# A change to a kernel

A Trainium2 kernel in Tile. Each change is traced through the code before it is run; then its result is given, and at the end why.

## The inputs

From the reference program:

~~~python
D_MODEL = 1024
BATCH = 1
SEQ = 2048
DEPTH = 2
DEC_BATCH = 8
DEC_SEQ = 4
PAST_LEN = 2048
PAGE_SIZE = 128
N_EVEN = (DEPTH + 1) // 2
N_ODD = DEPTH // 2
A_HEADS = 4
A_HEAD_DIM = D_MODEL // 8
A_WIDTH = A_HEADS * A_HEAD_DIM
B_HEADS = 4
B_HEAD_DIM = D_MODEL // 8
B_WIDTH = B_HEADS * B_HEAD_DIM
C_HEADS = 4
C_KEY_WIDTH = D_MODEL // 2
C_VAL_WIDTH = D_MODEL
C_KEY_DIM = C_KEY_WIDTH // C_HEADS
C_VAL_DIM = C_VAL_WIDTH // C_HEADS
C_GATE_RANK = 16
GLA_GATE_NORMALIZER = 16.0
CHUNK = 64
Q_BLOCK = 128
EVEN_IN = 4 * A_WIDTH + 4 * B_WIDTH + B_HEADS
ODD_IN = 2 * C_KEY_WIDTH + 2 * C_VAL_WIDTH + C_GATE_RANK
EPS = 1e-6
kernel_name = 'hgrn2_fox_gla_hybrid_step'
_drawn_inputs = setup_inputs
def setup_inputs(seed: int = 0) -> dict:
    key = jax.random.key(seed)
    ks = jax.random.split(key, 24)
    n_pages = PAST_LEN // PAGE_SIZE
    n_used = DEC_BATCH * n_pages
    n_pool = n_used + (n_used + 3) // 4
    nrm = jax.random.normal
    page_table = jax.random.permutation(ks[0], n_pool)[:n_used].reshape(DEC_BATCH, n_pages).astype(jnp.int32)
    return {
        'x_prompt': nrm(ks[1], (BATCH, SEQ, D_MODEL), jnp.float32),
        'x_sample': nrm(ks[2], (DEC_BATCH, DEC_SEQ, D_MODEL), jnp.float32),
        'cache_fox_k': nrm(ks[3], (N_EVEN, n_pool, PAGE_SIZE, B_HEADS, B_HEAD_DIM), jnp.float32),
        'cache_fox_v': nrm(ks[4], (N_EVEN, n_pool, PAGE_SIZE, B_HEADS, B_HEAD_DIM), jnp.float32),
        'cache_fox_logf': jax.nn.log_sigmoid(8.0 + 0.5 * nrm(ks[5], (N_EVEN, n_pool, PAGE_SIZE, B_HEADS), jnp.float32)),
        'state_hgrn': 0.5 * nrm(ks[6], (N_EVEN, DEC_BATCH, A_HEADS, A_HEAD_DIM, A_HEAD_DIM), jnp.float32),
        'state_gla': nrm(ks[7], (N_ODD, DEC_BATCH, C_HEADS, C_KEY_DIM, C_VAL_DIM), jnp.float32),
        'page_table': page_table,
        'norm_even': 1.0 + 0.1 * nrm(ks[8], (N_EVEN, D_MODEL), jnp.float32),
        'w_in_even': nrm(ks[9], (N_EVEN, D_MODEL, EVEN_IN), jnp.float32) * D_MODEL ** -0.5,
        'b_fox_f': 4.0 + 0.5 * nrm(ks[10], (N_EVEN, B_HEADS), jnp.float32),
        'lb_logits': 0.5 * nrm(ks[11], (N_EVEN + 1, A_WIDTH), jnp.float32),
        'hgrn_gain': 1.0 + 0.1 * nrm(ks[12], (N_EVEN, A_WIDTH), jnp.float32),
        'w_out_even': nrm(ks[13], (N_EVEN, A_WIDTH + B_WIDTH, D_MODEL), jnp.float32) * (A_WIDTH + B_WIDTH) ** -0.5,
        'norm_odd': 1.0 + 0.1 * nrm(ks[14], (N_ODD, D_MODEL), jnp.float32),
        'w_in_odd': nrm(ks[15], (N_ODD, D_MODEL, ODD_IN), jnp.float32) * D_MODEL ** -0.5,
        'w_gla_gate': nrm(ks[16], (N_ODD, C_GATE_RANK, C_KEY_WIDTH), jnp.float32) * C_GATE_RANK ** -0.5,
        'b_gla_gate': 0.1 * nrm(ks[17], (N_ODD, C_KEY_WIDTH), jnp.float32),
        'gla_gain': 1.0 + 0.1 * nrm(ks[18], (N_ODD, C_VAL_WIDTH), jnp.float32),
        'w_out_odd': nrm(ks[19], (N_ODD, C_VAL_WIDTH, D_MODEL), jnp.float32) * C_VAL_WIDTH ** -0.5,
        'final_norm': 1.0 + 0.1 * nrm(ks[20], (D_MODEL,), jnp.float32),
    }
def setup_inputs(seed=0):
    import zlib
    import numpy as np
    out = dict(_drawn_inputs(seed))
    spreads = {}
    factors = {'cache_fox_k': 3.876, 'cache_fox_v': 3.029, 'cache_fox_logf': 59.444}
    for name, (base, spread) in spreads.items():
        noise = np.random.default_rng([zlib.crc32(name.encode()), seed]).standard_normal(out[name].shape)
        drawn = base * np.exp(spread * noise) if base else spread * noise
        out[name] = __import__('jax').numpy.asarray(drawn.astype(out[name].dtype))
    for name, factor in factors.items():
        out[name] = (out[name] * factor).astype(out[name].dtype)
    return out
~~~

## The kernel

This version passes the check below. Parts that the changes do not touch are left out, as marked.

~~~python
from contextlib import ExitStack
import concourse.bass as bass
import concourse.tile as tile
from concourse import mybir
from concourse._compat import with_exitstack
from concourse.masks import make_identity
F32 = mybir.dt.float32
F32R = mybir.dt.float32r
BF16 = mybir.dt.bfloat16
I32 = mybir.dt.int32
I8 = mybir.dt.int8
AF = mybir.ActivationFunctionType
# ... lines 13 to 15 left out
P = 128
D = 1024
KT = D // P
T = 2048
HALF = 1024
DB, DS = 8, 4
TS = DB * DS
NTOK = T + TS
NPG = 16
NH = 4
EPS = 1e-6
WU = 272
LAG_N = 1
ASK = 1
# ... lines 30 to 38 stand in the diff
LIN3_A = 30000.0
# ... lines 40 to 46 stand in the diff
SCALE = 128.0 ** -0.5
LEVELS = (1, 2, 4, 8, 16, 32, 64)
def as32(ap):
    return ap.bitcast(F32)
# ... lines 51 to 65 left out
    for _ in g:
        pass
class Parts(tuple):
    def __new__(cls, both):
        self = super().__new__(cls, (both[:, 0], both[:, 1]))
        self.both = both
        return self
class Kern:
# ... lines 74 to 76 left out
        self.loaded = {}
    def consts(self):
        nc, i = self.nc, self.i
        cp = self.ctx.enter_context(self.tc.tile_pool(name="const", bufs=1))
# ... lines 81 to 86 left out
        self.ident = cp.tile([P, P], F32, name="ident")
# ... lines 88 to 193 left out
        t = pool.tile(shape, F32, tag="rs_t", name=f"rst_{nm}")
        nc.vector.tensor_scalar(t, ss, 1.0 / n, EPS, ALU.mult, ALU.add)
        r = pool.tile(shape, F32, tag="rs_r", name=f"rsr_{nm}")
        nc.gpsimd.tensor_tensor(r, t, self.mhalf[: shape[0]].to_broadcast(shape), ALU.pow)
        return r
    def norm_groups(self, pool, pps, act, hf, get_tile, gain, tags=("gr", "o")):
        nc = self.nc
        tiles = self.ttiles(hf)
        def mk(grp):
            xs = []
            def prep():
                for c0, n in grp:
                    xt = get_tile(c0, n)
                    sq = pool.tile([P, D], BF16, tag="th", name=f"nsq{c0}")
                    ss = pool.tile([P, 1], F32, tag="nss", name=f"nss{c0}")
# ... lines 209 to 212 left out
            def turn():
                c0 = grp[0][0]
                if grp[-1][0] == HALF:
                    self.sam = None
                for k in range(KT):
                    ps = pps.tile([P, 512], F32, tag=tags[k % 2], name=f"nt{c0}_{k}")
                    w = 0
                    for (_, n), xn in zip(grp, xs):
                        nc.tensor.transpose(ps[:, w : w + n], xn[:n, k * P : (k + 1) * P], self.ident[:n, :n])
                        w += n
                    self.split_evac(ps[:, :w], act[0][:, k, c0 : c0 + w], act[1][:, k, c0 : c0 + w],
                                    gain[:, k : k + 1])
# ... lines 225 to 227 left out
    def handover(groups, first, last=iter(())):
        for t in range(len(groups) + 3):
# ... lines 230 to 237 left out
            if t >= 3:
                c = next(first, None)
# ... lines 240 to 242 left out
        yield from first
    def split_evac(self, ps, hi, lo, scale):
        nc = self.nc
        self.last_a = nc.scalar.activation(hi, ps, AF.Copy, scale=scale)
        self.last_v = nc.vector.scalar_tensor_tensor(lo, ps, scale, as32(hi), ALU.mult, ALU.subtract)
    def load_unit(self, pool, w, cols, nm, first=None):
# ... lines 249 to 275 stand in the diff
        nc.tensor.matmul(ps, lh[0], rh[0], start=first, stop=False)
        nc.tensor.matmul(ps, lh[0], rh[1], start=False, stop=False)
        nc.tensor.matmul(ps, lh[1], rh[0], start=False, stop=last)
    def proj_fm(self, pps, act, W, off, M, hf, evac, nm):
        for c0, n in self.segs(hf):
            ps = pps.tile([P, 512], F32, tag="pj", name=f"pf_{nm}{c0}")
            for k in range(KT):
                self.mm3(ps[:M, :n], [x[:, k, off : off + M] for x in W],
# ... lines 284 to 286 left out
    def proj_tm(self, pps, act, W, hf, evac, nm, width=256, pairs=True):
        tl = self.ttiles(hf)
        per = 2 if width == 256 and pairs else 1
        for g in range(0, len(tl), per):
            grp = tl[g : g + per]
# ... lines 292 to 296 left out
            ps = pps.tile([P, per, width], F32, tag="pj", name=f"pt_{nm}{g}")
# ... lines 298 to 303 left out
    def few_rows(self, pps, act, W, c0, nm):
        nc = self.nc
        if self.sam is None:
            self.sam = self.few.tile([P, KT, 2, TS], F32R, tag="sam", name=f"sam_{nm}")
            for j, x in enumerate(act):
                nc.vector.tensor_copy(self.sam[:, :, j], as32(x[:, :, c0 : c0 + TS]))
        ps = pps.tile([P, 2, 256], F32, tag="pj", name=f"pS_{nm}")
# ... lines 311 to 313 left out
        t = self.few.tile([P, 512], F32, tag="c2", name=f"few_{nm}")[:TS, :256].unsqueeze(1)
# ... lines 315 to 318 left out
    def silu2(self, wp, dst, ps, n, nm):
        nc = self.nc
        th = wp.tile([P, 512], F32, tag="th", name=f"th_{nm}")
        nc.scalar.activation(th[:, :n], ps, AF.Tanh, scale=0.5)
        nc.vector.scalar_tensor_tensor(dst, th[:, :n], 1.0, ps, ALU.add, ALU.mult)
    def lin_attn(self, wp, pps, hf, h, dv, q, f, k, v, vs, sg, gain, S, s0, s_out, p_out, ydst, nm):
# ... lines 325 to 327 left out
        sc, scs = self.scT[h % 2], self.scTs[h % 2]
        def pair_sums(x, y, w, tag):
            pd = wp.tile([P, 512], F32, tag="pd", name=f"pd_{nm}{tag}")
# ... lines 331 to 350 left out
        cpb = 512 // dv
        late = []
        def finish(po, g, rows, ncol, cnt):
            ss = wp.tile([P, cpb], F32, tag="ss", name=f"ss_{nm}{g}")
            on = wp.tile([P, cpb, dv], F32, tag="c2", name=f"on_{nm}{g}")
# ... lines 356 to 360 left out
            def out(c0, dcol):
                for t in range(nt):
# ... lines 363 to 368 left out
                    for x in range(2 if g == "S" else 1):
                        yo, src, gate = y[:, :w], py[:, :w], sg[t][:, c0 : c0 + w]
                        if g == "S":
                            src = bass.AP(py.tensor, py.offset + 16 * x, [py.ap[0], [36, 4], [1, DS]])
# ... lines 373 to 377 left out
        def levels(ws):
            for w in ws:
# ... lines 380 to 386 left out
                else:
                    span = max(2 * w, 32)
                    M, N = span - w, span // 2
# ... lines 390 to 395 left out
                    for r in range(0, P, span):
                        src = ps[r : r + M]
# ... lines 398 to 405 left out
                if hf == 0 and w <= 2:
                    ps = pps.tile([P, 4, 64], F32, tag="gr", name=f"gls_{nm}{w}")
                    rhs = q[:, HALF:n].rearrange("p (b two j) -> p b two j", two=2, j=w)[:, :, 1]
                    nc.tensor.matmul(ps[:TS, 0, : TS // 2], k[:, HALF:n], rhs, start=True, stop=True)
                    dst = scs.rearrange("p g (b two j) -> p g b two j", two=2, j=w)[:, :, :, 1]
                    mask = self.mlev[w][:TS, : TS // 2].rearrange("p (b j) -> p b j", j=w)
                    src = ps[:TS, 0, : TS // 2].rearrange("p (b j) -> p b j", j=w)
                    sh = [TS, 4, TS // 2 // w, w]
                    nc.vector.copy_predicated(dst, mask.unsqueeze(1).to_broadcast(sh), src.unsqueeze(1).to_broadcast(sh))
# ... lines 415 to 417 left out
                kv = k[:, :m].rearrange("p (b two j) -> p b two j", two=2, j=w)
                fv = f[:, :m].rearrange("p (b two j) -> p b two j", two=2, j=w)
                t0, t1 = fv[:, :, 0, w - 1 : w], fv[:, :, 1, w - 1 : w]
                nc.vector.tensor_tensor(xv[:, :, 1], xv[:, :, 1], t0.to_broadcast([P, nb, w]), ALU.mult)
# ... lines 422 to 435 stand in the diff
                nc.vector.tensor_tensor(k3[64:], pk[64:r3, 0], as32(k3[64:]), ALU.subtract)
                nc.scalar.activation(v3[:TS], vs, AF.Copy)
                nc.scalar.activation(v3[64:], vs, AF.Copy)
                nc.vector.tensor_tensor(v3[TS:64], vs, as32(v3[:TS]), ALU.subtract)
                ksrc = as32(k3)
            else:
                r3, v3 = TS, vs
                nc.tensor.transpose(pk[:TS, 0], k[:, HALF:n], self.ident)
                ksrc = pk[:TS, 0]
            kpad = [wp.tile([r3, 4, P], F32R if dv == 256 else F32, tag="kt", name=f"kpad_{nm}{j}") for j in range(2)]
            for j in range(2):
                nc.vector.tensor_tensor(kpad[j], ksrc.unsqueeze(1).to_broadcast([r3, 4, P]),
                                        self.rowmask[:r3, 4 * j : 4 * j + 4].unsqueeze(2).to_broadcast([r3, 4, P]),
                                        ALU.mult)
            po = pps.tile([P, cpb, dv], F32, tag="o", name=f"oS_{nm}")
            nc.tensor.matmul(po[:, 0], scs.rearrange("p g t -> p (g t)"), vs, start=True, stop=False)
            yield 300
            dec = f[:, HALF:n].rearrange("p (b t) -> p b t", t=DS)[:, :, DS - 1]
            for half in range(2):
# ... lines 455 to 464 left out
                yield 2.4 * dv
                for x, sb in enumerate(sbs):
                    b0 = 4 * half + x * cpb
                    st = pps.tile([P, cpb, dv], F32, tag="st", name=f"stS_{nm}{b0}")
                    for j in range(cpb):
                        nc.tensor.matmul(st[:, j], kpad[half][:, (b0 + j) % 4], v3, start=True, stop=True)
                    yield 213 * cpb
                    nc.gpsimd.tensor_tensor(sb, sb, dec[:, b0 : b0 + cpb].unsqueeze(2).to_broadcast([P, cpb, dv]),
                                            ALU.mult)
                    nc.vector.tensor_tensor(sb, sb, st, ALU.add)
                    nc.sync.dma_start(s_out[b0 : b0 + cpb].rearrange("b k v -> k b v"), sb)
            fn = finish(po, "S", P, dv, 1)
            yield 440
            fn(HALF, T)
        yield from levels(LEVELS[:2])
        if hf == 0:
# ... lines 481 to 516 stand in the diff
            if len(late) > 1:
                fn, a, b = late.pop(0)
# ... lines 519 to 525 stand in the diff
    def even_half(self, hf, act, wpool, wp, pps, npool, S):
        nc, i, o = self.nc, self.i, self.o
        w = i["w_in_even"][0]
        n = self.ncols(hf)
        sg, v, vs, q, f, k = {}, {}, {}, {}, {}, {}
        def c4(nm):
            return wp.tile([P, HALF + TS], F32, tag="c4", name=nm)
        def unit(cols, nm, run):
            return (lambda first=None: self.load_unit(wpool, w, cols, nm + str(hf), first), run)
        U = {}
        def mk_v(hp):
            def run(W):
                for h in (2 * hp, 2 * hp + 1):
                    v[h] = wp.tile([P, 8, P], F32, tag="v4", name=f"v{hf}{h}")
                    vs[h] = wp.tile([TS, P], F32, tag="vs", name=f"vs{hf}{h}")
                def ev(ps, g, cnt, m):
                    for j, h in enumerate((2 * hp, 2 * hp + 1)):
                        src = ps[:, :, j * P : (j + 1) * P]
# ... lines 544 to 549 left out
        def mk_g(hp):
            def run(W):
                for j in range(2):
                    h = 2 * hp + j
                    sg[h] = wp.tile([P, HALF + TS], F32, tag="sg", name=f"sg{hf}{h}")
# ... lines 555 to 582 left out
                        t = wp.tile([P, 512], F32, tag="c2", name=f"B{which}{hf}{h}{c0}")
# ... lines 584 to 591 left out
        def mk_bkv(hp, which):
            wide = which == "v" and hp == 0
            width = 260 if wide else 256
            def run(W):
                cs = slice(hp * 256, hp * 256 + 256)
                held = []
                def ev(ps, g, cnt, m):
# ... lines 599 to 602 left out
                        held[:] = [wp.tile([P, 2, 256], F32, tag="c2", name=f"B{which}{hf}{hp}{g}")]
# ... lines 604 to 620 left out
                    if which == "k":
                        pk = pps.tile([P, 2, 256], F32, tag="gr", name=f"BkT{hf}{hp}{g}")
# ... lines 623 to 627 left out
                        ks = wp.tile([P, 2, 256], F32, tag="c2", name=f"BkS{hf}{hp}{g}")
# ... lines 629 to 645 left out
        def lin(h):
            return self.lin_attn(wp, pps, hf, h, P, q[h], f[h], k[h], v[h], vs[h], [sg[h]],
                                 self.g_hgrn[:, h : h + 1], S[h], i["state_hgrn"][0, :, h],
                                 o["hgrn_s"][0, :, h], o["hgrn_p"][0, 0, h], [self.yT[0][h]], f"A{hf}{h}")
        return U, lin
    def phase_even(self):
        tc, nc, i = self.tc, self.nc, self.i
        def pool(name, **kw):
# ... lines 654 to 665 stand in the diff
            for hf in range(2):
                def get_x(c0, m, hf=hf):
                    t = wp.tile([P, HALF + TS], F32, tag="c4", name=f"nx{hf}_{c0}")[:, :D]
                    src = i["x_prompt"][0, hf * HALF + c0 : hf * HALF + c0 + m] if c0 < HALF else \
                        i["x_sample"].rearrange("b t d -> (b t) d")
                    self.last_x = nc.sync.dma_start(t[:m], src)
                    return t
                U, lin = self.even_half(hf, act, wpool, wp, pps, nrm, S)
                order = ["v0", "g0", "qf0", "qf1", "Bq0", "Bg0", "v1", "g1", "qf2", "qf3", "Bq1", "Bg1",
                         "Bk0", "Bv0", "Bk1", "Bv1"]
                us = [U[x] for x in order]
                groups = self.norm_groups(nrm, pps, act, hf, get_x, self.g_even)
                first = self.handover(groups, self.dense(us, 0, 1), last)
# ... lines 679 to 685 stand in the diff
                        self.more_consts(wp)
                else:
                    next(first)
                    self.loaded[us[0][0]] = us[0][0]()
                drain(first)
                cost = 20800.0
                drain(self.dense(us, 1, 3))
                drain(mux(lin(0), LIN_E[hf], self.dense(us, 3, 5), 2 * cost))
                drain(mux(lin(1), LIN_E[hf], self.dense(us, 5, 8), 3 * cost))
                drain(self.dense(us, 8, 9))
                drain(mux(lin(2), LIN_E[hf], self.dense(us, 9, 11), 2 * cost))
                drain(mux(lin(3), LIN_E[hf], self.dense(us, 11, 14), 3 * cost))
                drain(self.dense(us, 14, 15))
                last = self.dense(us, 15, 16)
            drain(last)
    def dense(self, us, a, b):
        def ask(x):
            if x < len(us) and us[x][0] not in self.loaded:
                self.loaded[us[x][0]] = us[x][0]()
# ... lines 705 to 730 left out
    def phase_fox(self):
        tc, nc, o = self.tc, self.nc, self.o
        with tc.tile_pool(name="fe", bufs=2, reuse_waits="tile") as f1, \
                tc.tile_pool(name="fx", bufs=2, reuse_waits="tile") as f0, \
                tc.tile_pool(name="fpa", bufs=2, space=PSUM, reuse_waits="tile") as pp1, \
                tc.tile_pool(name="fpb", bufs=2, space=PSUM, reuse_waits="tile") as pp0:
            fx = Pool(f0, {"vh": 5, "vl": 5, "P": 17, "th": 3, "tl": 3, "sg": 2, "y": 1},
# ... lines 738 to 746 left out
            with tc.tile_pool(name="fs", bufs=1, side="right", reuse_waits="tile") as s0:
# ... lines 748 to 751 left out
                prompt = self.fox_prompt(fx, pps, ntri, caus)
                drain(mux(prompt, FOX_P, self.fox_sample(fs, pps), FOX_S))
    def load_split(self, fx, src, nm, tag):
        nc = self.nc
        r = fx.tile([P, 512], F32, tag="raw", name=f"raw_{nm}")
        if len(src.shape) == 3:
            nc.sync.dma_start(r.rearrange("p (c d) -> p c d", d=src.shape[2]), src)
        else:
            nc.sync.dma_start(r, src)
        hi = fx.tile([P, 512], F32R, tag=tag + "h", name=f"h_{nm}")
        lo = fx.tile([P, 512], F32R, tag=tag + "l", name=f"l_{nm}")
        nc.scalar.activation(hi, r, AF.Copy)
        nc.gpsimd.tensor_tensor(lo, r, as32(hi), ALU.subtract)
        return hi, lo
# ... lines 766 to 771 stand in the diff
                cbs[h] = fx.tile([P, T], F32, tag="cb", name=f"cb{h}")
            cb = cbs[h]
            pc = pps.tile([P, 4, P], F32, tag="t", name=f"pc{h}{g}")
            for c in range(4):
# ... lines 776 to 784 left out
        def loads(h, G):
            gs = slice(G * 512, (G + 1) * 512)
            Q[h, G] = self.load_split(fx, self.qTd[h][:, gs], f"q{h}{G}", "q")
# ... lines 788 to 791 left out
            SG[h, G] = fx.tile([P, 512], F32, tag="sg", name=f"fsg{h}{G}")
            nc.sync.dma_start(SG[h, G], self.sgd[h][:, gs])
        def scores(h, G, b):
# ... lines 795 to 801 left out
            for j in range(G + 1):
# ... lines 803 to 805 left out
                lt = fx.tile([P, 512], F32, tag="P", name=f"L{h}{tb}{j}")
                L.append((lt, w))
                parts = [(0, 512, cb[:, j * 512 : j * 512 + 512])] if j < G else \
                    ([(0, b * P, cb[:, j * 512 : j * 512 + b * P])] if b else []) + [(b * P, (b + 1) * P, cm)]
                for a, e, bs in parts:
# ... lines 811 to 815 left out
            nm = fx.tile([P, 8], F32, tag="st1", name=f"nm{h}{tb}")
# ... lines 817 to 819 left out
            if G:
                nc.vector.reduce_sum(nm[:, 1:2], nm[:, 2 : 3 + G], axis=mybir.AxisListType.X)
                nc.vector.reciprocal(nm[:, 1:2], nm[:, 1:2])
            else:
                nc.vector.reciprocal(nm[:, 1:2], nm[:, 2:3])
            for lt, w in L:
# ... lines 826 to 857 stand in the diff
        groups = [(h, G) for h in range(NH) for G in range(4)]
        loads(0, 0)
        pv, ns = iter(()), 0
        for j, (h, G) in enumerate(groups):
            rows = []
            for b in range(4):
                rows.append((yield from scores(h, G, b)))
                if b == 0 and j + 1 < len(groups):
                    loads(*groups[j + 1])
                for _ in range(ns // 4):
# ... lines 868 to 871 left out
            po = pps.tile([P, 512], F32, tag="o", name=f"fo{h}{G}")
            if j + 1 < len(groups):
                pv, ns = values(h, G, rows, po, 0, 4), 4 * (G + 1)
        yield from values(h, G, rows, po, 0, 2)
        yield from values(h, G, rows, po, 2, 4)
    def fox_sample(self, fs, pps):
# ... lines 878 to 880 left out
        def one(shape, name, dt=F32):
# ... lines 882 to 885 left out
        def page(cache, b, j):
            b0, nb = (0, DB) if cache == "cache_fox_k" else (b // 4 * 4, 4)
# ... lines 888 to 894 left out
            if cache == "cache_fox_k":
                first, step = j % 4 == 0, 1
            else:
                first, step = b == b0, 4
# ... lines 899 to 938 left out
        psf = pps.tile([P, NH, P], F32, tag="sc", name="psf")
        for h in range(NH):
            pt = pps.tile([P, 512], F32, tag="kt", name=f"lfT{h}")
            nc.tensor.transpose(pt[:, :P], lfp[:, :, h], self.ident)
            lt = fs.tile([P, 512], F32, tag="kt", name=f"lfTs{h}")
# ... lines 944 to 964 left out
        def turn(n):
            c, b, h = n // (DB * NH), n // NH % DB, n % NH
            if h == 0:
                pages[c, b] = [page("cache_fox_k", b, 4 * c + j) for j in range(4)]
            pgs = pages[c, b]
            pk = pps.tile([P, 512], F32, tag="kt", name=f"pkt{c}{b}{h}")
            for j in range(4):
                nc.tensor.transpose(pk[:, j * P : (j + 1) * P], pgs[j][:, h * P : (h + 1) * P], self.ident)
            kt = fs.tile([P, 512], F32, tag="kt", name=f"kts{c}{b}{h}")
            if n % 3 == 0:
                nc.scalar.activation(kt, pk, AF.Copy)
            else:
                nc.vector.tensor_copy(kt, pk)
            return kt
        LAG = 2
        kts = {}
        total = 4 * DB * NH
        sc = None
# ... lines 983 to 990 left out
                sc = pps.tile([P, 512], F32, tag="sc", name=f"sc{c}")
# ... lines 992 to 1004 left out
        sc = pps.tile([P, 512], F32, tag="sc", name="scn")
# ... lines 1006 to 1018 left out
        for g in range(4):
            pt = pps.tile([P, 4, NH, DB, DS], F32, tag="kt", name=f"ppt{g}")
# ... lines 1021 to 1027 left out
        pt = pps.tile([P, 4, NH, DB, DS], F32, tag="kt", name="pptn")
# ... lines 1029 to 1031 left out
        oS = fs.tile([P, 512], F32, tag="kt", name="oS")
        nc.gpsimd.memset(oS, 0.0)
        for g in range(2):
            pv = pps.tile([P, 512], F32, tag="sc", name=f"pv{g}")
# ... lines 1036 to 1047 left out
            pt = pps.tile([P, NH, 4, 32], F32, tag="kt", name=f"oT{g}")
            for h in range(NH):
                nc.tensor.transpose(pt[:, h].rearrange("p b r -> p (b r)"), oS[:, h * P : (h + 1) * P], self.ident)
            for h in range(NH):
                nc.vector.tensor_tensor(ys[:, h, 4 * g : 4 * g + 4], pt[:, h, :, 4 * h : 4 * h + 4],
                                        sgs[:, h, 16 * g : 16 * g + 16].rearrange("p (b t) -> p b t", t=DS), ALU.mult)
            yield 440
# ... lines 1055 to 1063 stand in the diff
                w = min(256, m - s)
                hi, lo = (x[:, :, c0 + s : c0 + s + w] for x in act)
# ... lines 1066 to 1074 stand in the diff
        if not first:
            return self.x1d[dc : dc + m]
        return i["x_prompt"][0, dc : dc + m] if dc < T else i["x_sample"].rearrange("b t d -> (b t) d")
    def out_units(self, hf, layer, act, wpool, wp, pps, x2=None, done=None):
        nc, i = self.nc, self.i
        w = i[("w_out_even", "w_out_odd")[layer]][0]
        def mk(u):
            cs = slice(u * 256, (u + 1) * 256)
            def ev(ps, g, cnt, m):
                c0 = self.ttiles(hf)[g][0]
                if x2 is None:
                    t = wp.tile([P, 2, 256], F32, tag="c2", name=f"xo{layer}{hf}{u}{g}")
                    src = self.rows(hf, c0, m * cnt, layer == 0)[:, cs].rearrange("(g p) d -> p g d", g=cnt)
                    nc.sync.dma_start(t[:m, :cnt], src)
                    nc.vector.tensor_tensor(t[:m, :cnt], ps, t[:m, :cnt], ALU.add)
                    dst = self.rows(hf, c0, m * cnt, False)[:, cs].rearrange("(g p) d -> p g d", g=cnt)
                    nc.sync.dma_start(dst, t[:m, :cnt])
                else:
                    for j in range(cnt):
                        d = x2[g + j][:m, cs]
                        nc.vector.tensor_tensor(d, ps[:, j], d, ALU.add)
                        if done:
# ... lines 1097 to 1103 stand in the diff
        nc, i, o = self.nc, self.i, self.o
        w = i["w_in_odd"][0]
        n = self.ncols(hf)
        q, f, k, v, vs, sg = {}, {}, {}, {}, {}, {}
        rT = wp.tile([80, HALF + TS], F32R, tag="rT", name=f"rT{hf}")
        def c4(nm):
            return wp.tile([P, HALF + TS], F32, tag="c4", name=nm)
        def unit(cols, nm, run):
            return (lambda: self.load_unit(wpool, w, cols, nm + str(hf)), run)
        def mk_v(h):
            width = 272 if h == 0 else 256
            def run(W):
                v[h] = wp.tile([P, 8, 256], F32, tag="v8", name=f"vC{hf}{h}")
                vs[h] = wp.tile([TS, 256], F32, tag="vs", name=f"vsC{hf}{h}")
                def ev(ps, g, cnt, m):
# ... lines 1119 to 1122 left out
                    if h == 0:
                        rt = wp.tile([P, 5, 16], F32, tag="rt", name=f"rt{hf}{g}")
                        rh = wp.tile([P, 16], F32R, tag="rh", name=f"rh{hf}{g}")
# ... lines 1126 to 1140 left out
                    ps = pps.tile([P, 512], F32, tag="pj", name=f"z{nm}{c0}")
# ... lines 1142 to 1157 left out
        def mk_g(h):
            def run(W):
                nm = f"C{hf}{h}"
                sg[h] = []
                for t in range(2):
                    s = wp.tile([P, HALF + TS], F32, tag="sg", name=f"sg{t}{nm}")
                    sg[h].append(s)
                    yield from self.proj_fm(pps, act, W, t * P, P, hf, lambda ps, c0, m: self.silu2(
                        wp, s[:, c0 : c0 + m], ps, m, f"{nm}{t}{c0}"), f"{nm}g{t}")
            return unit([(2048 + h * 256, 256)], f"Cg{h}", run)
        us = []
        for h in range(NH):
            us += [mk_v(h), mk_qk(h), mk_g(h)]
        def lin(h):
            return self.lin_attn(wp, pps, hf, h, 256, q[h], f[h], k[h], v[h], vs[h], sg[h],
                                 self.g_gla[:, 2 * h : 2 * h + 2], S[h], i["state_gla"][0, :, h],
                                 o["gla_s"][0, :, h], o["gla_p"][0, 0, h],
                                 [self.yT[1][2 * h + t] for t in range(2)], f"C{hf}{h}")
        return us, lin
    def phase_odd(self):
        tc, nc, i, o = self.tc, self.nc, self.i, self.o
        def pool(name, **kw):
            return tc.tile_pool(name=name, bufs=1, reuse_waits="tile", **kw)
# ... lines 1181 to 1190 stand in the diff
                def get(c0, m):
                    t = wp.tile([P, HALF + TS], F32, tag="c4", name=f"x1r{hf}{c0}")[:, :D]
                    nc.sync.dma_start(t[:m], self.rows(hf, c0, m, False))
                    return t
                return get
            def final_norm(hf, c0, m, xt):
                sq = wp.tile([P, D], BF16, tag="th", name=f"fsq{hf}{c0}")
                ss = wp.tile([P, 1], F32, tag="nss", name=f"fss{hf}{c0}")
                nc.scalar.activation(sq[:m], xt, AF.Square, accum_out=ss[:m])
                r = self.rstd(wp, ss[:m], [m, 1], D, f"f{hf}{c0}")
                nc.vector.scalar_tensor_tensor(xt, xt, r, gb[:m], ALU.mult, ALU.mult)
                dst = o["y_p"][0, hf * HALF + c0 : hf * HALF + c0 + m] if m == P else \
                    o["y_s"].rearrange("b t d -> (b t) d")
                nc.sync.dma_start(dst, xt)
            def out0(hf):
                return self.out_units(hf, 0, act, wpool, wp, pps)
            def ask(us):
                self.loaded[us[0][0]] = us[0][0]()
            def layer(hf, us):
                drain(self.dense(us, 1, 3))
                for h in range(3):
                    drain(mux(lin(h), LIN_O[hf], self.dense(us, 3 * h + 3, 3 * h + 6), 66000.0))
            def start(hf, us, last, get):
                tags = ("gr", TAG1 if hf else "o")
                return self.handover(self.norm_groups(wp, pps, act, hf, get, self.g_odd, tags),
                                     self.dense(us, 0, 1), last)
# ... lines 1217 to 1231 stand in the diff
            ask(us)
            drain(start(0, us, self.dense(ou, 3, 4), lambda c0, n: x1[c0 // P]))
            layer(0, us)
            us1, lin1 = self.odd_half(1, act, wpool, wp, pps, S)
            def second():
                ou = out0(1)
                self.y_to_act(1, 0, act)
                yield from self.dense(ou, 0, 3)
                ask(us1)
                yield from start(1, us1, self.dense(ou, 3, 4), get_x1(1))
            drain(mux(lin(3), LIN3_A, second(), 130000.0))
            lin = lin1
            layer(1, us1)
            gb = wp.tile([P, HALF + TS], F32, tag="rT", name="gb")[:, :D]
            nc.sync.dma_start(gb, i["final_norm"].unsqueeze(0).to_broadcast([P, D]))
            ssq = wp.tile([P, 8, NH], F32, tag="sam", name="ssq")
            def done(u, j, xt, cs):
                sq = wp.tile([P, D], BF16, tag="th", name=f"fsq1{j}{u}")
# ... lines 1250 to 1253 left out
                ss = wp.tile([P, 1], F32, tag="nss", name=f"fss1{j}")
# ... lines 1255 to 1261 left out
            def third():
                ou = self.out_units(0, 1, act, wpool, wp, pps)
# ... lines 1264 to 1271 left out
                    t = wp.tile([P, 8, 256], F32, tag="v8", name=f"fx{c0}").rearrange("p a b -> p (a b)")[:, :D]
# ... lines 1273 to 1276 left out
class Pool:
    def __init__(self, pool, bufs, *others):
        self.pool, self.bufs, self.others = pool, bufs, others
    def tile(self, shape, dt, tag, name):
        for o in self.others:
            if tag in o.bufs:
                return o.tile(shape, dt, tag, name)
        if isinstance(self.bufs.get(tag), str):
            tag = self.bufs[tag]
        return self.pool.tile(shape, dt, tag=tag, name=name, bufs=self.bufs.get(tag))
# ... lines 1287 to 1300 left out
def kernel(**inputs):
# ... lines 1302 to 1305 left out
    arrays, ins, outs = {}, {}, {}
# ... lines 1307 to 1309 left out
        ins[name] = nc.dram_tensor(f"in_{name}", a.shape, mybir.dt.from_np(a.dtype), kind="ExternalInput").ap()
    for name, shape in OUT_SHAPES:
        outs[name] = nc.dram_tensor(f"out_{name}", shape, F32, kind="ExternalOutput").ap()
# ... lines 1313 to 1316 left out
~~~

## The check

Each version is built for the chip and then run in the instruction-level simulator with its race detector on. The run must end, and the outputs must be finite and agree with the reference within bounds. A version can fail by a data race, a semaphore race, a deadlock, NaN or inf, wrong values, a read of memory that it has not written, or a refusal by the build. The simulator fills memory that was never written with NaN and refuses most reads of bytes that still belong to an earlier tile. Tile gives a tile its slot at its first write; tiles of one tag take their slots in the order in which the code first writes them, while other ready work may be reordered; a deadlock over slots is found when the kernel is built. The race detector takes semaphore waits and drains, with what follows from them, as order. Queue order serves between TensorE's matmuls and transposes, except in the row-tile case below; on another engine it does not order a compute instruction's write after an earlier compute instruction's read, whatever the distance. It also counts as data races, when nothing orders them, two engines on one PSUM bank and 32-partition quadrant, reads included; two matmuls from different row tiles of one tiling mode into one bank and quadrant; and two Pool instructions in which different Q7 cores both read or both write the same 16 partitions, the cores being counted from each operand's start partition. A wait on an engine's compute instruction covers its earlier compute instructions. Most reads of SBUF or PSUM bytes last written under another tensor's name are refused, padding included.

## Change 1, to the kernel above

~~~diff
--- before.py
+++ after.py
@@ -30,9 +30,18 @@
 S0 = 12000.0
 SC_C = 700.0
 Z_C = 4000.0
+OC4 = 6
+OC2 = 4
+EC2 = 4
+EWR = 2
+ETH = 2
+EY = 3
+OY = 2
+VPOOL = 1
 TAG1 = "o"
 PRT = ("st", "o")
-ANCH = (0, 0)
+GATE = -6
+NG = 2
 WSPLIT = 4
 FOX_S = 300000.0
 FOX_P = 270000.0
@@ -40,7 +49,7 @@
 LIN_E = (21000.0, 17000.0)
 LIN_O = (31000.0, 23000.0)
 LIN3_B = 30000.0
-YPOOL = (2, 4, 6)
+YPOOL = (2, 6)
 DEC = 3000.0
 PV_C = 3500.0
 NEG = -1e30
@@ -249,27 +258,23 @@
         nc = self.nc
         width = sum(n for _, n in cols)
         W = Parts(pool.tile([P, 2, KT, WU], F32R, tag="w", name=f"w_{nm}"))
-        wh, wl = W
         h = KT // WSPLIT
         for a in range(WSPLIT):
             if first and a:
-                wr = first.tile([P, HALF + TS], F32, tag="sg", name=f"wr_{nm}{a}")[:, : h * WU]
-                wr = wr.rearrange("p (k c) -> p k c", c=WU)
+                raw = self.few.tile([P, h * width], F32, tag=first, name=f"wr_{nm}{a}")
+                raw = raw.rearrange("p (k c) -> p k c", c=width)
             else:
-                wr = pool.tile([P, h, WU], F32, tag="wr", name=f"wr_{nm}{a}")
+                raw = pool.tile([P, h, WU], F32, tag="wr", name=f"wr_{nm}{a}")[:, :, :width]
             off = 0
             for c, n in cols:
                 src = w[a * h * P : (a + 1) * h * P, c : c + n].rearrange("(k p) c -> p k c", p=P)
-                if n < 64:
-                    with nc.allow_non_contiguous_dma(reason="a few columns"):
-                        nc.sync.dma_start(wr[:, :, off : off + n], src)
-                else:
-                    nc.sync.dma_start(wr[:, :, off : off + n], src)
+                with nc.allow_non_contiguous_dma(reason="a few columns"):
+                    nc.sync.dma_start(raw[:, :, off : off + n], src)
                 off += n
-            hi = wh[:, a * h : (a + 1) * h, :width]
-            nc.scalar.activation(hi, wr[:, :, :width], AF.Copy)
+            hi, lo = (x[:, a * h : (a + 1) * h, :width] for x in W)
+            nc.scalar.activation(hi, raw, AF.Copy)
             eng = nc.vector if first and a % 2 else nc.gpsimd
-            eng.tensor_tensor(wl[:, a * h : (a + 1) * h, :width], wr[:, :, :width], as32(hi), ALU.subtract)
+            eng.tensor_tensor(lo, raw, as32(hi), ALU.subtract)
         return W
     def mm3(self, ps, lh, rh, first, last):
         nc = self.nc
@@ -422,14 +427,14 @@
                 nc.gpsimd.tensor_tensor(kv[:, :, 0], kv[:, :, 0], t1.to_broadcast([P, nb, w]), ALU.mult)
                 nc.vector.tensor_tensor(t1, t1, t0, ALU.mult)
         def decode():
-            xpad = wp.tile([P, DB, TS], F32, tag="xpad", name=f"xpad_{nm}")
+            xpad = wp.tile([P, DB, TS], F32, tag="vp" if dv == 256 else "xpad", name=f"xpad_{nm}")
             nc.gpsimd.tensor_tensor(xpad, q[:, HALF:n].unsqueeze(1).to_broadcast([P, DB, TS]), self.bmask, ALU.mult)
             pk = pps.tile([P, 4, P], F32, tag="gr", name=f"ktS_{nm}")
             if dv == 256:
                 r3 = 3 * TS
                 hl = wp.tile([P, 512], F32R, tag="pd", name=f"hl_{nm}")
                 k3, v3 = hl[:r3, 256:384], hl[:r3, :256]
-                kr = wp.tile([P, 512], F32, tag="c2", name=f"kr_{nm}")[:, :r3]
+                kr = wp.tile([P, 512], F32, tag="vp", name=f"kr_{nm}")[:, :r3]
                 nc.vector.tensor_copy(kr.rearrange("p (g t) -> p g t", t=TS), k[:, HALF:n].unsqueeze(1).to_broadcast([P, 3, TS]))
                 nc.tensor.transpose(pk[:r3, 0], kr, self.ident)
                 nc.scalar.activation(k3, pk[:r3, 0], AF.Copy)
@@ -481,36 +486,64 @@
             yield from mux(decode(), DEC, levels(LEVELS[2:]), 5000.0)
         else:
             yield from levels(LEVELS[2:])
-        kts = []
-        for g in range(2):
+        split = dv == 256
+        def parts(src, tag, nm2, eng):
+            t = Parts(wp.tile([P, 2] + list(src.shape[1:]), F32R, tag=tag, name=f"{tag}_{nm}{nm2}"))
+            nc.scalar.activation(t[0], src, AF.Copy)
+            eng.tensor_tensor(t[1], src, as32(t[0]), ALU.subtract)
+            return t
+        def turn(g, cnt):
             pk = pps.tile([P, 4, P], F32, tag="gr", name=f"kt_{nm}{g}")
-            for c in range(4):
-                ch = 4 * g + c
+            for c in range(cnt):
+                ch = cnt * g + c
                 nc.tensor.transpose(pk[:, c], k[:, ch * P : (ch + 1) * P], self.ident)
+            if split:
+                return parts(pk[:, :cnt], "kt", f"k{g}", nc.vector)
             kt = wp.tile([P, 4, P], F32, tag="kt", name=f"kts_{nm}{g}")
             nc.scalar.activation(kt, pk, AF.Copy)
-            kts.append(kt)
-            yield 440
+            return kt
+        def vpart(ch):
+            return parts(v[:, ch], "vp", str(ch), (nc.gpsimd, nc.vector)[ch % 2] if VPOOL else nc.vector)
+        if not split:
+            kts = []
+            for g in range(2):
+                kts.append(turn(g, 4))
+                yield 440
         for g in range(8 // cpb):
             st = pps.tile([P, cpb, dv], F32, tag="st", name=f"st_{nm}{g}")
             po = pps.tile([P, cpb, dv], F32, tag="o", name=f"o_{nm}{g}")
-            for c in range(cpb):
-                ch = g * cpb + c
-                nc.tensor.matmul(st[:, c], kts[ch // 4][:, ch % 4], v[:, ch], start=True, stop=True)
-            yield cpb * 1.7 * dv
+            if split:
+                if g == 0:
+                    kt, vp = turn(0, 2), [vpart(0), vpart(1)]
+                sp = parts(sc[:, 2 * g : 2 * g + 2], "pd", f"s{g}", nc.vector)
+                yield 220
+                for c in range(2):
+                    self.mm3(st[:, c], [x[:, c] for x in kt], vp[c], True, True)
+            else:
+                for c in range(cpb):
+                    ch = g * cpb + c
+                    nc.tensor.matmul(st[:, c], kts[ch // 4][:, ch % 4], v[:, ch], start=True, stop=True)
+            yield cpb * (1.25 if split else 1.7) * dv
             for c in range(cpb):
                 ch = g * cpb + c
                 first = hf == 0 and ch == 0
-                cur, nxt = S[:, ch % 2], S[:, (ch + 1) % 2]
+                cur, nxt = S[ch % 2], S[(ch + 1) % 2]
+                if split:
+                    self.mm3(po[:, c], [x[:, c] for x in sp], vp[c], True, first)
+                    if ch < 6:
+                        vp[c] = vpart(ch + 2)
+                    if c == 0 and g < 3:
+                        kt = turn(g + 1, 2)
                 if not first:
-                    nc.tensor.matmul(po[:, c], q[:, ch * P : (ch + 1) * P], cur, start=True, stop=False)
-                nc.tensor.matmul(po[:, c], sc[:, ch], v[:, ch], start=first, stop=True)
+                    nc.tensor.matmul(po[:, c], q[:, ch * P : (ch + 1) * P], cur, start=not split, stop=split)
+                if not split:
+                    nc.tensor.matmul(po[:, c], sc[:, ch], v[:, ch], start=first, stop=True)
                 if first:
                     nc.vector.tensor_copy(nxt, st[:, c])
                 else:
                     nc.vector.scalar_tensor_tensor(nxt, cur, f[:, (ch + 1) * P - 1 : (ch + 1) * P], st[:, c],
                                                    ALU.mult, ALU.add)
-                yield 3.4 * dv
+                yield (2.95 if split else 3.4) * dv
             fn = finish(po, g, P, dv, cpb)
             c0 = g * cpb * P
             late.append((fn, c0, hf * HALF + c0))
@@ -519,7 +552,7 @@
                 fn(a, b)
                 yield 440
         if hf == 1:
-            nc.sync.dma_start(p_out, S[:, 0])
+            nc.sync.dma_start(p_out, S[0])
         for fn, a, b in late:
             yield 440
             fn(a, b)
@@ -654,12 +687,13 @@
             return tc.tile_pool(name=name, bufs=1, reuse_waits="tile", **kw)
         with pool("act", side="right") as ap, pool("w", side="right") as w0, pool("wl", side="right") as wp1, \
                 pool("wk") as wp0, pool("nrm") as n0, pool("stt") as sp, pool("ps", space=PSUM) as pp0:
-            wpool = Pool(w0, {"w": 2, "wr": 3})
-            wp = Pool(wp0, {"c4": 7, "sam": 1, "v4": 3, "sg": 3, "pd": 1, "kt": 2, "y": 2, "xpad": 1, "vs": 3,
-                            "ss": 2, "rs_t": 2, "rs_r": 2}, Pool(wp1, {"c2": 4, "th": 2}))
+            wpool = Pool(w0, {"w": 2, "wr": EWR})
+            wp = Pool(wp0, {"c4": 7, "sam": 1, "v4": 3, "sg": 3, "pd": 1, "kt": 2, "y": EY, "xpad": 1, "vs": 3,
+                            "ss": 2, "rs_t": 2, "rs_r": 2}, Pool(wp1, {"c2": EC2, "th": ETH}))
             pps = Pool(pp0, {"pj": 3, "gr": 2, "st": 1, "o": 2})
             nrm = Pool(n0, {"th": 1, "nss": 4, "rs_t": 4, "rs_r": 4})
-            S = [sp.tile([P, 2, P], F32, name=f"S{h}") for h in range(NH)]
+            S1 = sp.tile([P, P], F32, name="S1")
+            S = [(sp.tile([P, P], F32, name=f"S{h}"), S1) for h in range(NH)]
             act = self.alloc_act(ap)
             self.few = wp
             last = iter(())
@@ -679,7 +713,7 @@
                 if hf == 0:
                     groups[0][0]()
                     groups[0] = (lambda: None, groups[0][1])
-                    self.loaded[us[0][0]] = us[0][0](wp)
+                    self.loaded[us[0][0]] = us[0][0]("sg")
                     drain(first)
                     with tc.issue_after(self.last_x.ins), tc.issue_after(self.last_a.ins), \
                             tc.issue_after(self.last_v.ins):
@@ -766,6 +800,7 @@
     def fox_prompt(self, fx, pps, ntri, caus):
         nc = self.nc
         cbs, K, V, Q, SG = {}, {}, {}, {}, {}
+        self.turns = []
         self.sample_done = False
         def bias(h, g):
             if g == 0:
@@ -826,32 +861,38 @@
                 nc.gpsimd.tensor_scalar(lt[:, :w], lt[:, :w], nm[:, 1:2], 0.5, ALU.mult, ALU.mult)
             return L
         def values(h, G, rows, po, b1, b2):
-            ns = 4 * G + b2
+            ns, per = 4 * G + b2, 4 // (b2 - b1)
             c1, c2 = b1 * P, b2 * P
             alone = self.sample_done
-            def turn(s):
-                b0 = max(b1, s - 4 * G)
-                c0 = b0 * P
-                tag = "kt" if alone and s % 2 else "t"
-                pt = pps.tile([P, 512], F32, tag=tag, name=f"pt{h}{G}{b1}{s}")
-                for b in range(b0, b2):
-                    nc.tensor.transpose(pt[:, b * P : (b + 1) * P],
-                                        rows[b][s // 4][0][:, (s % 4) * P : (s % 4 + 1) * P], self.ident)
-                th = fx.tile([P, 512], F32R, tag="th", name=f"th{h}{G}{b1}{s}")
-                tl = fx.tile([P, 512], F32R, tag="tl", name=f"tl{h}{G}{b1}{s}")
-                a = nc.scalar.activation(th[:, c0:c2], pt[:, c0:c2], AF.Copy)
-                v = nc.vector.tensor_tensor(tl[:, c0:c2], pt[:, c0:c2], as32(th[:, c0:c2]), ALU.subtract)
-                if (b1, s) == ANCH:
-                    self.anchor = a, v
-                return th, tl, c0
-            ahead = [turn(s) for s in range(2 if alone else 1)]
-            for s in range(ns):
-                if s + len(ahead) < ns:
-                    ahead.append(turn(s + len(ahead)))
-                th, tl, c0 = ahead.pop(0)
-                vv = [x[:, (s % 4) * P : (s % 4 + 1) * P] for x in V[h, s // 4]]
-                self.mm3(po[:, c0:c2], vv, [th[:, c0:c2], tl[:, c0:c2]], s == 0, s == ns - 1)
-                yield (c2 - c0) * 2.1
+            def turn(j):
+                tag = "kt" if alone and j % 2 else "t"
+                pt = pps.tile([P, 512], F32, tag=tag, name=f"pt{h}{G}{b1}{j}")
+                w, parts = 0, []
+                for s in range(j * per, min(j * per + per, ns)):
+                    b0 = max(b1, s - 4 * G)
+                    w = max(w, b0 * P if per == 1 else 0)
+                    parts.append((s, w, b0 * P))
+                    for b in range(b0, b2):
+                        nc.tensor.transpose(pt[:, w : w + P], rows[b][s // 4][0][:, (s % 4) * P : (s % 4 + 1) * P],
+                                            self.ident)
+                        w += P
+                th = fx.tile([P, 512], F32R, tag="th", name=f"th{h}{G}{b1}{j}")
+                tl = fx.tile([P, 512], F32R, tag="tl", name=f"tl{h}{G}{b1}{j}")
+                a = parts[0][1]
+                self.turns.append((
+                    nc.scalar.activation(th[:, a:w], pt[:, a:w], AF.Copy),
+                    nc.vector.tensor_tensor(tl[:, a:w], pt[:, a:w], as32(th[:, a:w]), ALU.subtract)))
+                return th, tl, parts
+            nj = -(-ns // per)
+            ahead = [turn(j) for j in range(2 if alone else 1)]
+            for j in range(nj):
+                if j + len(ahead) < nj:
+                    ahead.append(turn(j + len(ahead)))
+                th, tl, parts = ahead.pop(0)
+                for s, a, c0 in parts:
+                    vv = [x[:, (s % 4) * P : (s % 4 + 1) * P] for x in V[h, s // 4]]
+                    self.mm3(po[:, c0:c2], vv, [x[:, a : a + c2 - c0] for x in (th, tl)], s == 0, s == ns - 1)
+                yield sum(c2 - c0 for _, _, c0 in parts) * 2.1
             y = fx.tile([P, 512], F32, tag="y", name=f"fy{h}{G}{b1}")
             nc.vector.tensor_tensor(y[:, c1:c2], po[:, c1:c2], SG[h, G][:, c1:c2], ALU.mult)
             nc.scalar.dma_start(self.yT[0][NH + h][:, G * 512 + c1 : G * 512 + c2], y[:, c1:c2])
@@ -1055,9 +1096,10 @@
         for h in range(NH):
             nc.sync.dma_start(self.yT[0][NH + h][:, T : T + TS], ys[:, h].rearrange("p b t -> p (b t)"))
         self.sample_done = True
-    def y_to_act(self, hf, layer, act):
+    def y_to_act(self, hf, layer, act, gates=()):
         nc = self.nc
         y = self.yT[layer]
+        gates = list(gates)
         self.sam = None
         for c0, m, dc in self.pieces(hf):
             for s in range(0, m, 256):
@@ -1066,9 +1108,14 @@
                 nc.sync.dma_start(as32(lo), y[:, :, dc + s : dc + s + w].rearrange("k p t -> p k t"))
                 for k in range(0, KT, 2):
                     h2, l2 = hi[:, k : k + 2], lo[:, k : k + 2]
-                    nc.scalar.activation(h2, as32(l2), AF.Copy)
                     eng = nc.gpsimd if layer == 0 and k in YPOOL else nc.vector
-                    eng.tensor_tensor(l2, as32(l2), as32(h2), ALU.subtract)
+                    with ExitStack() as st:
+                        if gates:
+                            for g in gates[0]:
+                                st.enter_context(self.tc.issue_after(g.ins))
+                            gates = gates[1:] or gates
+                        nc.scalar.activation(h2, as32(l2), AF.Copy)
+                        eng.tensor_tensor(l2, as32(l2), as32(h2), ALU.subtract)
     def rows(self, hf, c0, m, first):
         i = self.i
         dc = T if c0 >= HALF else hf * HALF + c0
@@ -1097,7 +1144,7 @@
                             done(u, g + j, x2[g + j], cs)
                         if layer == 0 and u == 3:
                             nc.sync.dma_start(self.rows(hf, c0 + j * P, m, False), x2[g + j][:m])
-            return (lambda: self.load_unit(wpool, w, [(u * 256, 256)], f"o{layer}{hf}{u}"),
+            return (lambda first=None: self.load_unit(wpool, w, [(u * 256, 256)], f"o{layer}{hf}{u}", first),
                     lambda W: self.proj_tm(pps, act, W, hf, ev, f"o{layer}{hf}{u}", pairs=not done or u < 3))
         return [mk(u) for u in range(4)]
     def odd_half(self, hf, act, wpool, wp, pps, S):
@@ -1181,10 +1228,12 @@
         with pool("act2", side="right") as ap, pool("w2") as w0, pool("c2") as c0, pool("stt2") as sp, \
                 pool("gwk") as wp0, pool("gps", space=PSUM) as pp0:
             wpool = Pool(w0, {"w": 2, "wr": 2})
-            wp = Pool(wp0, {"c4": 6, "sam": 1, "pd": 1, "kt": 2, "y": 2, "xpad": 1, "v8": 2, "vs": 2, "rT": 1,
-                            "ss": 2, "rs_t": 2, "rs_r": 2, "sg": 3, "rt": 2, "rh": 2, "nss": 2}, Pool(c0, {"c2": 4, "th": "c2"}))
+            wp = Pool(wp0, {"c4": OC4, "sam": 1, "pd": 1, "kt": 2, "y": OY, "vp": 2, "v8": 2, "vs": 2, "rT": 1,
+                            "ss": 2, "rs_t": 2, "rs_r": 2, "sg": 3, "rt": 2, "rh": 2, "nss": 2}, Pool(c0, {"c2": OC2, "th": "c2"}))
             pps = Pool(pp0, {"pj": 3, "gr": 2, "st": 1, "o": 2})
-            S = [sp.tile([P, 2, 256], F32, name=f"SG{h}") for h in range(NH)]
+            S1 = sp.tile([P, 256], F32, name="SG")
+            S = [sp.tile([P, 256], F32, name=f"SG{h}") for h in range(NH)]
+            S = [(x, S1) for x in S]
             act = self.alloc_act(ap)
             self.few = wp
             def get_x1(hf):
@@ -1217,15 +1266,15 @@
             def row_tiles(hf, first):
                 r = []
                 for j, (c0, m) in enumerate(self.ttiles(hf)):
-                    t = wp.tile([P, HALF + TS], F32, tag="c4" if j < 6 else "sg", name=f"row{hf}_{j}")[:, :D]
+                    t = wp.tile([P, HALF + TS], F32, tag="c4" if j < OC4 else "sg", name=f"row{hf}_{j}")[:, :D]
                     nc.sync.dma_start(t[:m], self.rows(hf, c0, m, first))
                     r.append(t)
                 return r
             x1 = []
             ou = self.out_units(0, 0, act, wpool, wp, pps, x1)
-            with tc.issue_after(self.anchor[0].ins), tc.issue_after(self.anchor[1].ins):
-                ask(ou)
-                self.y_to_act(0, 0, act)
+            with tc.issue_after(self.turns[-15][0].ins):
+                self.loaded[ou[0][0]] = ou[0][0]("c2")
+            self.y_to_act(0, 0, act, self.turns[GATE:])
             x1 += row_tiles(0, True)
             drain(self.dense(ou, 0, 3))
             us, lin = self.odd_half(0, act, wpool, wp, pps, S)
~~~

### Trace

1. The hunks in order.
 - Constants: OC4=6, OC2=4, EC2=4, EWR=2, EY=3, VPOOL=1, GATE=-6; YPOOL loses 4.
 - `load_unit`: the staging tile `raw` comes from `self.few` under tag `first`, or from tag "wr"; one DMA form; same hi/lo split.
 - `decode`: for dv 256, xpad and kr move to tag "vp".
 - `lin_attn` main loop: for dv 256, k, v and sc are split into F32R pairs (tags "kt", "vp", "pd") and multiplied through `mm3`. `S[:, x]` becomes `S[x]`.
 - `p_out` reads `S[0]`.
 - `phase_even`: "wr" 3 to 2, "y" 2 to 3, and S becomes four [P,P] tiles plus a shared S1.
 - `fox_prompt`/`values`: several s blocks packed in one "t" bank; `self.turns` recorded.
 - `y_to_act`: gates by `issue_after`.
 - `out_units`: a `first` argument.
 - `phase_odd`: "vp": 2, a shared state tile named "SG".
 - The ask of `ou` is gated on `turns[-15]`.

2. `load_unit`. With WSPLIT 4, h = 2, and width is 256 to 272. `raw` for a ≥ 1 is [P, 512] for width 256, under "sg" (slots of 1056 floats) or "c2" (512 floats). The first even unit is v0 and the first out unit has 256 columns, so 512 floats fit both. For a = 0, `raw` is the "wr" tile cut to `:width`, and every read stays within the columns written. `eng` is Pool or Vector on SBUF operands, which is legal. This closes.

3. `values`. For b1=0, b2=4, per = 1: s = 4G+2 gives b0 = 2, w = 256, blocks 2 and 3 fill 256:512, a = 256, c0 = 256, and the slice a : a+512-256 is 256:512. Right. For b1=2, b2=4 at G=3: ns = 16, per = 2, nj = 8. Turn 7 takes s = 14 (b0 = 2, w = 0, two blocks) and s = 15 (b0 = 3, w = 256, one block), so w ends at 384. The reads are 0:256 and 256:384, all written. For b1=0, b2=2: ns = 14, nj = 7. The final calls record 7+8 = 15 turns, so `turns[-15]` is the first turn of the last group. It exists, and it stands before the gated instructions in program order.

4. Could the gates in `y_to_act` form a cycle? Each gate is a fox instruction traced earlier, and it does not depend on layer 0's `act` writes. The six pairs are used one after another, the last repeated. No back edge arises.

5. The split path in `lin_attn`, dv 256, cpb = 2. At g = 0, kt = turn(0,2) transposes chunks 0 and 1, and vp holds chunks 0 and 1. `st[:, c]` takes three matmuls and 2 KiB fills one bank. For po, c = 0: mm3 starts with start=True, then q·cur with start=False, stop=True. Then c = 1 starts, which clears the bank's written bits, but group 0 has finished by then, so nothing accumulates onto cleared bits. In the first chunk of half 0 there is no q·cur, and mm3 closes with last=True.

6. "vp" slots: at ch = 0, `vpart(2)` is first written after both the st and po uses of chunk 0 are traced, so the slot of chunk 0 can be released. A middle trip, ch = 5, writes chunk 7; ch = 6 and 7 write none. In decode, xpad takes one slot and kr the other; both have only uses inside decode on the printed lines. The mux finishes decode before the loop. "kt" with 2 slots: turn(g+1) after the st matmuls of g needs no live older tile. "pd" with 1: sp of g is last read at c = 1, before sp of g+1 is written. These close. `parts` on pk reads PSUM through ScalarE and VectorE, one PSUM input per instruction; `vpart` on Pool reads v and hi in SBUF.

7. State contents. ch = 0 reads S[0] of the head and writes S1; ch = 1 reads S1 and writes S[0]; ch = 7 reads S1 and writes S[0]. Each half ends in S[0], so the carry to half 1 and `p_out` are right, provided S1 and each S[h][0] are separate storage. The heads run one after another, so one scratch is logically enough. Are they separate?

8. `phase_even` now has `S1 = sp.tile([P, P], F32, name="S1")` followed by `S = [(sp.tile([P, P], F32, name=f"S{h}"), S1) for h in range(NH)]`. The names in the second line are S0, S1, S2, S3. The name "S1" is used twice in pool "stt", which is opened with bufs=1 and neither call gives a tag. What is the default tag? In the previous version, four tiles made by one comprehension in this pool, all live across both halves, coexisted with bufs=1. They had one call site and differed only in the name; a shared tag would have given them one slot and no way to run. So the untagged slot follows the name. The scratch and head 1's state then share tag "S1" with one slot. Duplicate names as such are not refused: `nsq{c0}` and `nt{c0}_{k}` repeat in both halves of passing code, under explicit tags.

9. The run by hand. The scratch takes slot "S1" at its first write, lin(0), half 0, ch 0: `nc.vector.tensor_copy(nxt, st[:, c])`. In lin(1), ch 0 writes the scratch again. At ch = 1, `cur` is the scratch and `nxt` is head 1's tile; the `scalar_tensor_tensor` must give head 1's tile its slot. That slot is freed only when every accessor of the scratch has finished. One of those accessors is this very instruction, which reads `cur`; others are the later chunks, lin(2), lin(3) and all of half 1. The write waits on a release that waits on the write itself. No order of ready work breaks it, since bufs=1.

10. Does the odd phase do the same? There the scratch is named "SG" and the heads "SG0" to "SG3", five distinct names. That one is clean, and the fault is only in the even phase.

11. Remaining: `self.few` in odd is wp, whose "c2" lives in c0's Pool and is reached through `others`. The `first` argument of `out_units` has a default, so the plain calls in `dense` stay valid. Even space: S drops from 4×1024 to 5×512 bytes, "wr" drops one slot and "y" gains one, which is small.

12. Weighing. The split arithmetic, the packed transposes and the gates hold on the printed lines. The name collision in pool "stt" stands on every schedule: an instruction reads the scratch and first-writes the tile that needs the scratch's only slot. The forecast is that scheduling finds a slot deadlock when the kernel is built, before any value is computed. The remaining doubt is whether the default tag follows the name.

Verdict before the run: it deadlocks (chance of passing: 5 in 100).

### Result

The version deadlocked.

~~~text
DeadlockException: Deadlock detected!
Tile S1_99 (needed by I-2607, InstTensorScalarPtr from kernel.py::544) is waiting for a slot of tag 'S1' (without tag= or offset=, a tile's tag is its name) of pool 'stt' (bufs=1); all of that tag's slots are held by S1_97.
Tile st_A011_2625 (needed by I-2627, InstMatmult from kernel.py::525) is waiting for a slot of tag 'st' of pool 'ps' (bufs=1); all of that tag's slots are held by st_A010_2546.
Tile pd_A02d1_3097 (needed by I-3100, InstTensorTensor from kernel.py::337) is waiting for a slot of tag 'pd' of pool 'wk' (bufs=1); all of that tag's slots are held by pd_A02d0_3058.
Tile wr_Bg102_3613 (needed by I-3614, InstDMACopy from kernel.py::272) is waiting for a slot of tag 'wr' of pool 'w' (bufs=2); all of that tag's slots are held by wr_Bg100_3605, wr_Bg101_3609.
Tile w_Bg10_3604 (needed by I-3607, InstActivation from kernel.py::275) is waiting for a slot of tag 'w' of pool 'w' (bufs=2); all of that tag's slots are held by w_Aqf30_2931, w_Bq10_3190.
Tile qA03_3068 (needed by I-3364, InstActivation from kernel.py::603) is waiting for a slot of tag 'c4' of pool 'wk' (bufs=7); all of that tag's slots are held by fA01_1138, fA02_2877, fA03_3069, kA02_2878, kA03_3070, qA01_1137, qA02_2876.
Tile pf_A03q704_3467 (needed by I-3468, InstMatmult from kernel.py::281) is waiting for a slot of tag 'pj' of pool 'ps' (bufs=3); all of that tag's slots are held by pS_Av01_2631, pf_A03q0_3339, pf_A03q352_3414.
If the tiles on a line above must be live at the same time, raise bufs= for their tag or give some of them another tag.
  line 1362, in kernel: with tile.TileContext(nc, schedule_with_timeline_sim=True) as tc:
~~~

## Trying a fix

Steps 8 and 9 found this fault. `S1_97` is the shared scratch and `S1_99` head 1's state; I-2607 is that head's `scalar_tensor_tensor` in the st_A010 group. The scratch needs a name of its own; the odd phase's "SG" needs no change.

~~~diff
--- before.py
+++ after.py
@@ -693,5 +693,5 @@
             pps = Pool(pp0, {"pj": 3, "gr": 2, "st": 1, "o": 2})
             nrm = Pool(n0, {"th": 1, "nss": 4, "rs_t": 4, "rs_r": 4})
-            S1 = sp.tile([P, P], F32, name="S1")
+            S1 = sp.tile([P, P], F32, name="SX")
             S = [(sp.tile([P, P], F32, name=f"S{h}"), S1) for h in range(NH)]
             act = self.alloc_act(ap)
~~~

The even pool then has five distinct default tags, "SX" and "S0" to "S3", each with one slot, so head 1's first write waits on no scratch. The five tiles take 2560 bytes per partition, against 4096 before the change. The other waits listed stand behind this one. The odd phase's split loop and its two "vp" slots were not reached by this result; their printed order closes, so only a modest doubt remains. Chance of passing: 87 in 100.

The patched version passed the check.

The run confirms that the scratch's own name removes the slot cycle, and that the split path, packed transposes and gates build and agree with the reference in the simulator; the patched version was not run on a chip. No run tested those hunks alone. The patch cures the fault, adds no order and gives up no part of the change. The odd phase shows no second collision.

## Why change 1 failed

The deciding rule is in the message's own words: without tag= or offset=, a tile's tag is its name. Two such SBUF or PSUM tiles with one name and bufs=1 in one pool therefore share one slot, and an instruction that reads one while first writing the other cannot be scheduled. Before the change, each head kept both states in one `[P, 2, P]` tile under its own name, S0 to S3, and no scratch existed.

On a chip. The build stops while the instructions are being ordered, so no program exists and nothing reaches a chip.

On a chip. The build stops while the instructions are being ordered, so no program exists and nothing reaches a chip.

The trace in hindsight. The forecast was right, and by the real cause, which steps 8 and 9 found. One side count in step 11 is off: by step 8's own finding, pool "stt" takes four slots of 512 bytes per partition in this version; five come only with the patched version. Step 7's "ch = 0 reads S[0] of the head" does not hold in half 0, where `first` copies `st` instead. The forecast rests on neither. The doubt left in step 12, whether an untagged tile's tag follows its name, is settled by the message. The failing run shows nothing of the split path's values or of the gates, since the build stopped first. The patched version passes the check with both. The trace named no second fault.

To carry over. When a change adds a tile with neither tag= nor offset= to a pool, take its name as its tag, expand every formatted name and tag in that pool, such as `f"S{h}"`, and check that no more tiles of that tag must be live at once than its `bufs` allows.
